# A change to a kernel

A Trainium2 kernel in raw Bass. Each change is traced through the code before it is run; then its result is given, and at the end why.

## The inputs

From the reference program:

~~~python
D_MODEL = 1024
BATCH = 1
SEQ = 256
DEPTH = 2
BRANCH_W = 512
N_BRANCH = 3
CONV_K = 3
POOL_WINDOWS = (2, 4, 8, 16)
N_POOL_GROUPS = 4
POOL_GROUP_W = BRANCH_W // N_POOL_GROUPS
N_HEADS = 8
N_KV_HEADS = 2
HEAD_DIM = 64
KV_W = N_KV_HEADS * HEAD_DIM
WINDOW = 128
BLOCK = 128
ROPE_THETA = 10000.0
NEG_INF = -1e30
D_FF = 3584
N_EXPERTS = 8
TOP_K = 2
D_FF_EXPERT = 1792
PLE_DIM = 256
EPS = 1e-6
OFF_CONV_C = BRANCH_W
OFF_CONV_U = 2 * BRANCH_W
OFF_POOL = 3 * BRANCH_W
OFF_Q = OFF_POOL + BRANCH_W
OFF_K = OFF_Q + N_HEADS * HEAD_DIM
OFF_V = OFF_K + KV_W
OFF_GATE = OFF_V + KV_W
D_IN = OFF_GATE + N_BRANCH * D_MODEL
kernel_name = 'hybrid_conv_pool_swa_moe_trunk'
_drawn_inputs = setup_inputs
def setup_inputs(seed: int = 0) -> dict:
    key = jax.random.key(seed)
    ks = jax.random.split(key, 24)
    def nrm(k, shape, scale):
        return jax.random.normal(k, shape, jnp.float32) * scale
    def gain(k, shape):
        return 1.0 + 0.01 * jax.random.normal(k, shape, jnp.float32)
    n_dense = (DEPTH + 1) // 2
    n_moe = DEPTH // 2
    return {
        'x': nrm(ks[0], (BATCH, SEQ, D_MODEL), 1.0),
        'p': nrm(ks[1], (DEPTH, BATCH, SEQ, PLE_DIM), 1.0),
        'positions': jnp.broadcast_to(jnp.arange(SEQ, dtype=jnp.int32), (BATCH, SEQ)),
        'norm_mix_g': gain(ks[2], (DEPTH, D_MODEL)),
        'w_in': nrm(ks[3], (DEPTH, D_MODEL, D_IN), D_MODEL ** -0.5),
        'conv_w': nrm(ks[4], (DEPTH, CONV_K, BRANCH_W), CONV_K ** -0.5),
        'pool_w': nrm(ks[5], (DEPTH, N_POOL_GROUPS, POOL_GROUP_W, POOL_GROUP_W), POOL_GROUP_W ** -0.5),
        'pool_scale': 1.0 + 0.1 * jax.random.normal(ks[6], (DEPTH, BRANCH_W), jnp.float32),
        'attn_sinks': nrm(ks[7], (DEPTH, N_HEADS), 1.0),
        'w_branch': nrm(ks[8], (DEPTH, N_BRANCH, BRANCH_W, D_MODEL), BRANCH_W ** -0.5),
        'w_out': nrm(ks[9], (DEPTH, D_MODEL, D_MODEL), D_MODEL ** -0.5),
        'norm_ffn_g': gain(ks[10], (DEPTH, D_MODEL)),
        'ffn_w_gu': nrm(ks[11], (n_dense, D_MODEL, 2 * D_FF), D_MODEL ** -0.5),
        'ffn_w_down': nrm(ks[12], (n_dense, D_FF, D_MODEL), D_FF ** -0.5),
        'moe_router': nrm(ks[13], (n_moe, D_MODEL, N_EXPERTS), D_MODEL ** -0.5),
        'moe_w_gu': nrm(ks[14], (n_moe, N_EXPERTS, D_MODEL, 2 * D_FF_EXPERT), D_MODEL ** -0.5),
        'moe_w_down': nrm(ks[15], (n_moe, N_EXPERTS, D_FF_EXPERT, D_MODEL), D_FF_EXPERT ** -0.5),
        'norm_ple_g': gain(ks[16], (DEPTH, D_MODEL)),
        'ple_w_proj': nrm(ks[17], (DEPTH, PLE_DIM, D_MODEL), PLE_DIM ** -0.5),
        'ple_w_gate': nrm(ks[18], (DEPTH, D_MODEL, D_MODEL), D_MODEL ** -0.5),
        'final_norm_g': gain(ks[19], (D_MODEL,)),
    }
def setup_inputs(seed=0):
    import zlib
    import numpy as np
    out = dict(_drawn_inputs(seed))
    spreads = {}
    factors = {'norm_mix_g': 2.716,
     'attn_sinks': 19.205,
     'norm_ffn_g': 13.046,
     'norm_ple_g': 200.0,
     'final_norm_g': 182.558,
     'p': 3.937,
     'ple_w_proj': 3.944,
     'ple_w_gate': 5.795}
    for name, (base, spread) in spreads.items():
        noise = np.random.default_rng([zlib.crc32(name.encode()), seed]).standard_normal(out[name].shape)
        drawn = base * np.exp(spread * noise) if base else spread * noise
        out[name] = __import__('jax').numpy.asarray(drawn.astype(out[name].dtype))
    for name, factor in factors.items():
        out[name] = (out[name] * factor).astype(out[name].dtype)
    return out
~~~

## The kernel

This version passes the check below. Parts that the changes do not touch are left out, as marked.

~~~python
from contextlib import ExitStack
import numpy as np
import concourse.bass as bass
from concourse import mybir
F32 = mybir.dt.float32
F32R = mybir.dt.float32r
I32 = mybir.dt.int32
U32 = mybir.dt.uint32
ALU = mybir.AluOpType
ACT = mybir.ActivationFunctionType
AX = mybir.AxisListType
P = 128
D = 1024
SEQ = 256
NB = SEQ // P
KD = D // P
DEPTH = 2
BW = 512
CH = BW // P
HEADS, KV_HEADS, HD = 8, 2, 64
HALF = HD // 2
D_FF = 3584
EXPERTS = 8
D_FFE = 1792
PLE = 256
EPS = 1e-6
NEG = -1e30
OFF_POOL, OFF_Q, OFF_K, OFF_GATE = 1536, 2048, 2560, 2816
RAW, SPLIT = 7, 3
TILE = 2048
BODY_F = 7
BODY_TILES = 3 * BODY_F
MIX, ATT, ATT_OUT = 2, 1, 11
PROJ_BANKS = (0, 2)
SCATTER_BANKS = (2, 0)
T_CHAN = 3
T_GATE = T_CHAN + 8
T_OUT = T_GATE + 18
FFN_BODIES = [D_FF // (256 * BODY_F), EXPERTS]
T_FFN = [T_OUT + 4, T_OUT + 5]
T_PROJ = [T_FFN[0] + BODY_TILES * FFN_BODIES[0], T_OUT + 4]
T_PLE = [T_PROJ[0] + 1, T_FFN[1] + BODY_TILES * FFN_BODIES[1]]
LAYER_T0 = [0, T_PLE[0] + 4]
N_TILES = LAYER_T0[1] + T_PLE[1] + 4
def swiglu_blocks(moe, kind, f):
    if moe:
        return (0,) if kind == "" else ()
    if f:
        return (0, 1) if kind == "" else ()
    return {"a": (), "b": (0,), "": (1,)}[kind]
# ... lines 51 to 72 left out
def turn_order(n):
    if n % 4 == 1:
        return [(b, half) for half in range(2) for b in range(NB)]
    return [(b, half) for b in range(NB) for half in range(2)]
def turn_bank(n, blk, half):
    return (6 + blk if half == 0 else 2 * blk) if n == 2 else (6, 4)[half] + blk
def trunk(nc, x, p, positions, norm_mix_g, w_in, conv_w, pool_w, pool_scale, attn_sinks, w_branch,
# ... lines 80 to 82 left out
    with ctx:
        def sb(name, shape, dt=F32):
            return ctx.enter_context(nc.sbuf_tensor(name, shape, dt))
        def sem(name):
            return ctx.enter_context(nc.semaphore(name))
        raw = sb("raw", [P, RAW, TILE])
        split = sb("split", [P, SPLIT, 2, TILE], F32R)
        X = sb("X", [P, NB, D])
        Y = sb("Y", [P, NB, D])
        M = sb("M", [P, NB, D])
# ... lines 93 to 125 left out
        ms = sb("ms", [P, NB, 2])
# ... lines 127 to 145 left out
        G = sb("G", [P, NB, P], F32R)
        GT = sb("GT", [P, SEQ], F32R)
# ... lines 148 to 165 left out
        ps = ctx.enter_context(nc.psum_tensor("ps", [P, 8, 512], F32))
# ... lines 167 to 176 left out
        ms_plus = sem("ms_plus")
        ms_ready, rstd_ready, y_ready = sem("ms_ready"), sem("rstd_ready"), sem("y_ready")
# ... lines 179 to 202 left out
        x_ffn = [sem(f"x_ffn{i}") for i in range(3)]
# ... lines 204 to 207 left out
        g_ready = [None] + [sem(f"g_ready{i}") for i in (1, 2)]
        route_done = [None] + [sem(f"route_done{i}") for i in (1, 2)]
        gT_ready = [None] + [sem(f"gT_ready{i}") for i in (1, 2)]
        ws_ready = [None] + [sem(f"ws_ready{i}") for i in (1, 2)]
        gathered = [None] + [sem(f"gathered{i}") for i in (1, 2)]
        xe_hi = [None] + [sem(f"xe_hi{i}") for i in (1, 2)]
        xe_lo = [None] + [sem(f"xe_lo{i}") for i in (1, 2)]
        ye_hi = [None] + [sem(f"ye_hi{i}") for i in (1, 2)]
        ye_lo = [None] + [sem(f"ye_lo{i}") for i in (1, 2)]
        scattered = [None] + [sem(f"scattered{i}") for i in (1, 2)]
        landed2 = [sem(f"landed2_{i}") for i in range(RAW)]
        hi_ready2, lo_ready2, tile_used2 = sem("hi_ready2"), sem("lo_ready2"), sem("tile_used2")
        stored = sem("stored")
        STREAMS = {1: (landed, hi_ready, lo_ready, tile_used),
                   2: (landed2, hi_ready2, lo_ready2, tile_used2)}
        def slot(t, s, n):
            return split[:, t % SPLIT, s, :].rearrange("p (k n) -> p k n", n=n)
        def raw_slot(t, n):
            return raw[:, t % RAW, :].rearrange("p (k n) -> p k n", n=n)
        def wait_product(eng, b, last, signal, n, t, i=0, per=0, stream=1):
            if b == last:
                eng.wait_ge(STREAMS[stream][3], t + 1 + i * per)
            else:
                eng.wait_ge(signal, n)
        def wait_half(eng, b, nh, signal, n0, t, i=0, per=0):
            if (b, nh) == (NB - 1, 1):
                eng.wait_ge(tile_used, t + 1 + i * per)
            else:
                eng.wait_ge(signal, n0 + 2 * b + nh + 1)
        def cols(nh):
            return slice(nh * 512, (nh + 1) * 512)
        def scores_of(u):
            return sc[:, :] if u % 3 == 2 else tmp[:, u % 3 * 512:(u % 3 + 1) * 512]
        def halves(a):
            return a.rearrange("p (h n) -> p h n", h=2)
        def two_banks(b0):
            return ps[:, b0:b0 + 2, :]
        block = ctx.enter_context(nc.Block())
        @block.sync
        def _(sp):
            def fetch(t, parts, i=0, per=0, stream=1):
                land, _, lo, _ = STREAMS[stream]
                if t >= RAW:
                    sp.wait_ge(lo, t - RAW + 1 + i * per)
                for dst, src in parts:
                    sp.dma_start(dst, src).then_inc(land[t % RAW], 32 // len(parts))
            def rows(w, k0, nk, c0, n):
                return w[k0 * P:(k0 + nk) * P, c0:c0 + n].rearrange("(k p) n -> p k n", p=P)
            def ffn(stream, t0, w_gu, w_down, d_ff, f0, i=0):
                j = 0
                for step, kind, f in body_schedule(False):
# ... lines 259 to 272 left out
                    j += 1
            def experts(stream, t0):
                with sp.Fori(0, EXPERTS) as e:
                    gu = moe_w_gu[0, bass.ds(e, 1)].rearrange("e k n -> (e k) n")
                    dn = moe_w_down[0, bass.ds(e, 1)].rearrange("e k n -> (e k) n")
                    ffn(stream, t0, gu, dn, D_FFE, 0, e)
            for b in range(NB):
                sp.dma_start(X[:, b, :], x[0, b * P:(b + 1) * P, :]).then_inc(x_in[b], 16)
            for l in range(DEPTH):
# ... lines 282 to 304 left out
                if l:
# ... lines 306 to 308 left out
                    with sp.If(more > 0):
# ... lines 310 to 312 left out
                        experts(2, BODY_TILES)
                        sp.wait_ge(lo_ready2, (EXPERTS + 1) * BODY_TILES)
                for i in range(4):
                    fetch(u + i, [(raw_slot(u + i, D), rows(ple_w_gate[l], 2 * i, 2, 0, D))])
# ... lines 317 to 323 left out
        def on_all(row):
            return row.broadcast_to([P, row.shape[-1]])
        @block.gpsimd
        def _(pool):
# ... lines 328 to 335 left out
            pool.iota(slot_row[:, :], pattern=[[1, P]], base=0, channel_multiplier=0,
                      allow_small_or_imprecise_dtypes=True).then_inc(consts, 1)
            pool.wait_ge(cstep, 3)
            pool.affine_select(out=ident[:, :], in_=ident[:, :], compare_op=ALU.not_equal, fill=1.0,
# ... lines 340 to 381 left out
                def chain(ins, n):
                    ins.then_inc(pool_step, 1)
                    pool.wait_ge(pool_step, n)
# ... lines 385 to 404 left out
            for l in range(DEPTH):
                for n in range(3):
                    if l and n == 2:
                        pool.wait_ge(logit_done, NB)
                        pool.memset(ye[:, :, :].bitcast(U32), 0).then_inc(ye_lo[1], 2)
                        pool.memset(GT[:, :].bitcast(U32), 0).then_inc(gT_ready[1], 1)
                    if n == 1:
# ... lines 412 to 419 left out
        def _(act):
            def split_hi(t, i=0, per=0, stream=1):
                land, hi, _, used = STREAMS[stream]
                visits = BODY_TILES // RAW if per else 0
                act.wait_ge(land[t % RAW], 32 * (t // RAW + 1) + i * (32 * visits))
                if t >= SPLIT:
                    act.wait_ge(used, t - SPLIT + 1 + i * per)
                act.activation(split[:, t % SPLIT, 0, :], raw[:, t % RAW, :], ACT.Copy).then_inc(hi, 1)
            def turn_hi(n, places=None):
                for at, (b, half) in enumerate(turn_order(n)):
                    if places is None or at in places:
                        act.wait_ge(turned, 4 * n + at + 1)
                        act.activation(hT[:, 0, 4 * half:4 * half + 4, b * P:(b + 1) * P],
                                       ps[:, turn_bank(n, b, half), :].rearrange("p (k n) -> p k n", k=4),
                                       ACT.Copy).then_inc(hT_hi, 1)
            def mean_square(b, nh, ready, count):
                act.wait_ge(ready, count)
                act.activation(Y[:, b, cols(nh)], X[:, b, cols(nh)], ACT.Square, scale=D ** -0.5,
                               accum_out=ms[:, b, nh:nh + 1]).then_inc(ms_ready, 1)
            def yn_hi_of(b):
                act.wait_ge(y_ready, 2 * (NB * 4 + b + 1))
                act.activation(yn[:, 0, b], Y[:, b, :], ACT.Copy).then_inc(yn_hi, 1)
            def proj_out_of(l, b):
                wait_half(act, b, 1, proj_done, 3 * l, LAYER_T0[l] + T_PROJ[l])
                act.activation(halves(M[:, b, :]), two_banks(PROJ_BANKS[b]), ACT.Copy
                               ).then_inc(proj_out, 1)
            def p_hi(l, bank):
                act.wait_ge(p_turned, l + 1)
                act.activation(pT[:, 0], ps[:, bank, :].rearrange("p (k n) -> p k n", k=2), ACT.Copy
                               ).then_inc(pT_hi, 1)
            def softmax_exp(l, u):
                nh, n = (4, P) if u < 2 else (2, SEQ)
                h0 = 4 * u if u < 2 else 2 * (u - 2)
                act.wait_ge(masked, 6 * l + u + 1)
                for h in range(nh):
                    s = scores_of(u)[:, h * n:(h + 1) * n]
                    act.activation(s, s, ACT.Exp, bias=nmx[:, u % 2, h:h + 1],
                                   accum_out=den[:, u % 2, h:h + 1])
                act.activation(esk[:, u % 2, 0:nh], esk[:, u % 2, 0:nh], ACT.Exp).then_inc(exped, 1)
            def body(s, nb, moe, t0, i, last_split):
                stream = 2 if s == 2 else 1
                aT = aT_moe if moe else aT_dense
                j = 0
                for step, kind, f in body_schedule(moe):
                    if step == "swiglu" or (step == "tile" and kind == "b"):
                        for b in swiglu_blocks(moe, kind, f):
                            wait_product(act, b, nb - 1, gu_done, f + 1 + i * BODY_F,
                                         t0 + (3 * f if f else 1), i, BODY_TILES, stream)
                            bank = 4 + (f % 2 if moe else b)
                            act.activation(sg[:, b, 0:256], ps[:, bank, 0:256], ACT.Silu
                                           ).then_inc(silu_ready[s], 1)
                    if step == "tile":
                        if j + 2 < BODY_TILES + last_split:
                            split_hi(t0 + j + 2, i, BODY_TILES, stream)
                        j += 1
                    elif step == "turn":
                        act.wait_ge(a_turned[s], f + 1 + i * BODY_F)
                        act.activation(aT[:, f % 2, 0], ps[:, 6 + f % 2, 0:nb * SEQ].rearrange(
                            "p (k n) -> p k n", k=2), ACT.Copy).then_inc(aT_hi[s], 1)
                    elif step == "route":
                        act.wait_ge(route_done[s], 1 + i)
                        act.activation(GT[:, :], ps[:, 2, 0:SEQ], ACT.Copy).then_inc(gT_ready[s], 1)
                    elif step == "gather":
                        gather_hi(s, 2 + i * 2)
                    elif step == "close" and moe:
                        act.wait_ge(STREAMS[stream][3], t0 + BODY_TILES + i * BODY_TILES)
                        act.wait_ge(ws_ready[s], 1 + i)
                        for nh in range(2):
                            act.activation(ye[:, 0, nh * 512:(nh + 1) * 512], ps[:, nh, :], ACT.Copy,
                                           scale=w_slot[:, 0:1]).then_inc(ye_hi[s], 1)
            def gather_hi(s, n):
                for half in range(2):
                    act.wait_ge(gathered[s], n + half + 1)
                    act.activation(xe[:, 0, 4 * half:4 * half + 4, :],
                                   ps[:, 2 + half, :].rearrange("p (k n) -> p k n", k=4), ACT.Copy
                                   ).then_inc(xe_hi[s], 1)
            def experts(s, t0):
                gather_hi(s, 0)
                if s == 2:
                    act.wait_ge(tile_used, LAYER_T0[1] + T_PLE[1])
                    act.sem_inc(hi_ready2, BODY_TILES)
                    for t in range(2):
                        split_hi(BODY_TILES + t, stream=2)
                with act.Fori(0, EXPERTS - 1) as e:
                    body(s, 1, True, t0, e, 2)
                body(s, 1, True, t0, EXPERTS - 1, 0)
            act.dma_start(pos_i[:, :], positions[0].rearrange("(b p) -> p b", p=P),
                          allow_slow_non_contiguous=True).then_inc(pos_in, 16)
            act.dma_start(freq[:, :], on_all(inv_freq)).then_inc(pos_in, 16)
            act.dma_start(g_row[:, :], on_all(gains[0])).then_inc(g_first, 16)
# ... lines 510 to 520 left out
            for l in range(DEPTH):
# ... lines 522 to 586 left out
                split_hi(t0 + T_OUT + 5)
                if l:
                    yn_hi_of(0)
                for nh in range(2):
                    mean_square(1, nh, x_out, 4 * l + nh + 3)
                turn_hi(4 * l + 2, (2, 3))
                if l == 0:
                    with act.Fori(0, FFN_BODIES[0]) as i:
                        body(0, NB, False, t0 + T_FFN[0], i, 2)
                    added, seen, halved = x_ffn[0], 1 + 4 * (FFN_BODIES[0] - 1), True
                else:
                    yn_hi_of(1)
                    proj_out_of(1, 0)
                    proj_out_of(1, 1)
                    act.wait_ge(sel_ready, 2)
                    act.activation(wts[:, :, 1:2], wts[:, :, 0:1], ACT.Exp).then_inc(route_step, 1)
                    split_hi(t0 + T_OUT + 6)
                    experts(1, t0 + T_FFN[1])
                    added, seen, halved = x_ffn[1], 1 + NB * EXPERTS, False
                u = t0 + T_PLE[l]
                if l:
                    act.wait_ge(routed, 1)
                    more = act.value_load(more_i[0:1, 0:1], min_val=0, max_val=1)
                    with act.If(more > 0):
                        experts(2, BODY_TILES)
                        act.wait_ge(tile_used2, (EXPERTS + 1) * BODY_TILES)
                        act.wait_ge(x_ffn[2], 1 + NB * (EXPERTS + 1))
                if l:
                    split_hi(u)
                for nh in range(2):
                    mean_square(0, nh, added, seen + (nh + 1 if halved else 1))
                if l == 0:
                    split_hi(u + 1)
                for nh in range(2):
                    mean_square(1, nh, added, seen + (nh + 3 if halved else 2))
                if l:
                    split_hi(u + 1)
                if l == 0:
                    proj_out_of(0, 0)
                turn_hi(4 * l + 3, (0, 1))
                if l == 0:
                    proj_out_of(0, 1)
                turn_hi(4 * l + 3, (2, 3))
                split_hi(u + 2)
                split_hi(u + 3)
# ... lines 632 to 647 left out
        def _(dve):
            done = [0]
            def chain(ins):
                done[0] += 1
                ins.then_inc(dve_step, 1)
                dve.wait_ge(dve_step, done[0])
            def split_lo(t, i=0, per=0, stream=1):
                _, hi, lo, _ = STREAMS[stream]
                dve.wait_ge(hi, t + 1 + i * per)
                dve.tensor_tensor(split[:, t % SPLIT, 1, :], raw[:, t % RAW, :],
                                  split[:, t % SPLIT, 0, :].bitcast(F32), ALU.subtract).then_inc(lo, 1)
            def norm(n, b):
                if n:
                    dve.wait_ge(g_in, 16 * n)
                else:
                    dve.wait_ge(g_first, 16)
                dve.wait_ge(rstd_ready, NB * n + b + 1)
                for nh in range(2):
                    dve.scalar_tensor_tensor(out=Y[:, b, cols(nh)], in0=X[:, b, cols(nh)],
                                             scalar=rstd[:, b:b + 1], in1=g_row[:, cols(nh)],
                                             op0=ALU.mult, op1=ALU.mult).then_inc(y_ready, 1)
            def turn_lo(n, places=None):
                for at, (b, half) in enumerate(turn_order(n)):
                    if places is None or at in places:
                        dve.wait_ge(hT_hi, 4 * n + at + 1)
                        ks = slice(4 * half, 4 * half + 4)
                        dve.tensor_tensor(hT[:, 1, ks, b * P:(b + 1) * P],
                                          ps[:, turn_bank(n, b, half), :].rearrange("p (k n) -> p k n", k=4),
                                          hT[:, 0, ks, b * P:(b + 1) * P].bitcast(F32), ALU.subtract
                                          ).then_inc(hT_lo, 1)
            def yn_lo_of(b):
                dve.wait_ge(yn_hi, b + 1)
                dve.tensor_tensor(yn[:, 1, b], Y[:, b, :], yn[:, 0, b].bitcast(F32), ALU.subtract
                                  ).then_inc(yn_lo, 1)
            def p_lo(l, bank):
                dve.wait_ge(pT_hi, l + 1)
                dve.tensor_tensor(pT[:, 1], ps[:, bank, :].rearrange("p (k n) -> p k n", k=2),
                                  pT[:, 0].bitcast(F32), ALU.subtract).then_inc(pT_lo, 1)
            def add_half_to_x(b, nh, bank, signal):
                dve.tensor_tensor(X[:, b, cols(nh)], ps[:, bank, :], X[:, b, cols(nh)], ALU.add
                                  ).then_inc(signal, 1)
            def add_to_x(b, b0, signal):
                dve.tensor_tensor(halves(X[:, b, :]), two_banks(b0), halves(X[:, b, :]), ALU.add
                                  ).then_inc(signal, 1)
# ... lines 692 to 708 left out
            def take_probs(l, u):
                dve.wait_ge(pr_turned, 6 * l + u + 1)
                dve.tensor_copy(prT[:, :, :], ps[:, 7, :].rearrange("p (c n) -> p c n", c=4)
                                ).then_inc(prT_ready, 1)
# ... lines 713 to 729 left out
            def scale_probs(l, u):
                nh = 4 if u < 2 else 2
                dve.wait_ge(exped, 6 * l + u + 1)
                chain(dve.tensor_tensor(rden[:, 0:nh], den[:, u % 2, 0:nh], esk[:, u % 2, 0:nh], ALU.add))
                chain(dve.reciprocal(rden[:, 0:nh], rden[:, 0:nh]))
                s3 = scores_of(u).rearrange("p (h n) -> p h n", h=nh)
                for h in range(nh):
                    ins = dve.tensor_scalar(s3[:, h, :], s3[:, h, :], rden[:, h:h + 1], None, ALU.mult)
                ins.then_inc(probs, 1)
            def build_g(s, col, signal):
                for b in range(NB):
                    ins = dve.tensor_scalar(G[:, b, :], slot_row[:, :], rank[:, b, bass.ds(col, 1)], None,
                                            ALU.is_equal)
                ins.then_inc(signal, 1)
            def gather_lo(s, n):
                for half in range(2):
                    dve.wait_ge(xe_hi[s], n + half + 1)
                    ks = slice(4 * half, 4 * half + 4)
                    dve.tensor_tensor(xe[:, 1, ks, :], ps[:, 2 + half, :].rearrange("p (k n) -> p k n", k=4),
                                      xe[:, 0, ks, :].bitcast(F32), ALU.subtract).then_inc(xe_lo[s], 1)
            def body(s, nb, moe, t0, i, last_split):
                stream = 2 if s == 2 else 1
                aT = aT_moe if moe else aT_dense
                j = 0
                for step, kind, f in body_schedule(moe):
                    if step == "swiglu" or (step == "tile" and kind == "b"):
                        for b in swiglu_blocks(moe, kind, f):
                            dve.wait_ge(silu_ready[s], nb * f + b + 1 + i * (nb * BODY_F))
                            bank = 4 + (f % 2 if moe else b)
                            dve.tensor_tensor(tmp[:, b * 256:(b + 1) * 256], ps[:, bank, 256:512],
                                              sg[:, b, 0:256], ALU.mult).then_inc(act_ready[s], 1)
                    if step == "tile":
                        if j + 2 < BODY_TILES + last_split:
                            split_lo(t0 + j + 2, i, BODY_TILES, stream)
                        j += 1
                    elif step == "turn":
                        dve.wait_ge(aT_hi[s], f + 1 + i * BODY_F)
                        dve.tensor_tensor(aT[:, f % 2, 1], ps[:, 6 + f % 2, 0:nb * SEQ].rearrange(
                            "p (k n) -> p k n", k=2), aT[:, f % 2, 0].bitcast(F32), ALU.subtract
                            ).then_inc(aT_lo[s], 1)
                    elif step == "scatter":
                        dve.wait_ge(scattered[s], f + 1 + i * NB)
                        add_to_x(f, SCATTER_BANKS[f], x_ffn[s])
                    elif step == "route":
                        dve.wait_ge(gT_ready[s], 2 + i)
                        dve.tensor_copy(w_slot[:, :], ps[:, 2, SEQ:SEQ + 1]).then_inc(ws_ready[s], 1)
                        build_g(s, i + 1 + (EXPERTS if s == 2 else 0), g_ready[s])
                    elif step == "gather":
                        gather_lo(s, 2 + i * 2)
                    elif step == "close" and moe:
                        for nh in range(2):
                            dve.wait_ge(ye_hi[s], nh + 1 + i * 2)
                            cols = slice(nh * 512, (nh + 1) * 512)
                            dve.scalar_tensor_tensor(out=ye[:, 1, cols], in0=ps[:, nh, :],
                                                     scalar=w_slot[:, 0:1], in1=ye[:, 0, cols].bitcast(F32),
                                                     op0=ALU.mult, op1=ALU.subtract).then_inc(ye_lo[s], 1)
                    elif step == "close":
                        for b in range(nb):
                            for nh in range(2):
                                wait_half(dve, b, nh, down_done, 3 * i, t0 + BODY_TILES - 1, i, BODY_TILES)
                                add_half_to_x(b, nh, 2 * b + nh, x_ffn[s])
            def experts(s, t0):
                dve.sem_inc(x_ffn[s], 1)
                if s == 2:
                    dve.memset(ye[:, :, :].bitcast(U32), 0).then_inc(ye_lo[s], 2)
                    dve.memset(GT[:, :].bitcast(U32), 0).then_inc(gT_ready[s], 1)
                    build_g(s, EXPERTS, g_ready[s])
                    gather_lo(s, 0)
                    dve.sem_inc(lo_ready2, BODY_TILES)
                    for t in range(2):
                        split_lo(BODY_TILES + t, stream=2)
                with dve.Fori(0, EXPERTS - 1) as e:
                    body(s, 1, True, t0, e, 2)
                body(s, 1, True, t0, EXPERTS - 1, 0)
                for b in range(NB):
                    dve.wait_ge(scattered[s], EXPERTS * NB + b + 1)
                    add_to_x(b, SCATTER_BANKS[b], x_ffn[s])
            PI = float(np.pi)
            def parts(value, bits, count):
                got = []
                for _ in range(count):
                    e = int(np.floor(np.log2(abs(value))))
                    q = 2.0 ** (e - bits + 1)
                    got.append(float(np.floor(value / q) * q))
                    value -= got[-1]
                return got
# ... lines 816 to 820 left out
            def take_off(period, bits, count):
                chain(dve.tensor_scalar(turns[:, 0], ang[:, 0], 1.0 / period, 12582912.0, ALU.mult, ALU.add))
                chain(dve.tensor_scalar(turns[:, 0], turns[:, 0], -12582912.0, None, ALU.add))
                for part in parts(period, bits, count):
                    chain(dve.scalar_tensor_tensor(out=ang[:, 0], in0=turns[:, 0], scalar=-part, in1=ang[:, 0],
                                                   op0=ALU.mult, op1=ALU.add))
# ... lines 827 to 842 left out
            for l in range(DEPTH):
# ... lines 844 to 952 left out
                if l == 0:
                    dve.sem_inc(x_ffn[0], 1)
                    with dve.Fori(0, FFN_BODIES[0]) as i:
                        body(0, NB, False, t0 + T_FFN[0], i, 2)
                    dve.wait_ge(x_ffn[0], 1 + 4 * FFN_BODIES[0])
                else:
                    dve.wait_ge(logit_done, NB)
# ... lines 960 to 1001 left out
                        chain(dve.scalar_tensor_tensor(out=comb[:, b, 0:EXPERTS], in0=hot[:, b, 1, :],
                                                       scalar=wts[:, b, 3:4], in1=comb[:, b, 0:EXPERTS],
                                                       op0=ALU.mult, op1=ALU.add))
                    chain(dve.tensor_copy(comb[:, :, EXPERTS:], comb[:, :, 0:EXPERTS]))
                    experts(1, t0 + T_FFN[1])
                    more = dve.value_load(more_i[0:1, 0:1], min_val=0, max_val=1)
                    with dve.If(more > 0):
                        experts(2, BODY_TILES)
                        dve.wait_ge(tile_used2, (EXPERTS + 1) * BODY_TILES)
                        dve.wait_ge(x_ffn[2], 1 + NB * (EXPERTS + 1))
                    dve.wait_ge(x_ffn[1], 1 + NB * (EXPERTS + 1))
                u = t0 + T_PLE[l]
                if l:
                    split_lo(u)
                norm(3 * l + 2, 0)
                if l == 0:
                    split_lo(u + 1)
                norm(3 * l + 2, 1)
                turn_lo(4 * l + 3, (0, 1))
                if l:
# ... lines 1022 to 1043 left out
        def _(pe):
            def product(dst, lh, rh, start, stop):
                pe.matmul(dst, lh[0], rh[0], start=start, stop=False)
                pe.matmul(dst, lh[0], rh[1], start=False, stop=False)
                return pe.matmul(dst, lh[1], rh[0], start=False, stop=stop)
            def pair(buf, *index):
                return [buf[(slice(None), s) + index] for s in range(2)]
            def tile_pair(t, n, k, cols):
                return [slot(t, s, n)[:, k, cols] for s in range(2)]
            def turn(n, src, ready, places=None):
                for at, (b, half) in enumerate(turn_order(n)):
                    if places is None or at in places:
                        pe.wait_ge(*ready(b, half))
                        for k in range(4):
                            ins = pe.transpose(ps[:, turn_bank(n, b, half), k * P:(k + 1) * P],
                                               src[:, b, (4 * half + k) * P:(4 * half + k + 1) * P],
                                               ident[:, :])
                        ins.then_inc(turned, 1)
            def y_of(n):
                return lambda b, half: (y_ready, 2 * (NB * n + b) + half + 1)
            def turn_p(l, bank):
                pe.wait_ge(p_in[l], 16)
                for k in range(2):
                    for b in range(NB):
                        ins = pe.transpose(ps[:, bank, k * SEQ + b * P:k * SEQ + (b + 1) * P],
                                           p_sb[:, b, k * P:(k + 1) * P], ident[:, :])
                ins.then_inc(p_turned, 1)
            def tokens(b):
                return slice(b * P, (b + 1) * P)
            def wide(t, tiles, n_tiles, lhs, banks, ready, done=None, between=None):
                for b in range(NB):
                    for condition in ready(b):
                        pe.wait_ge(*condition)
                    for i in tiles:
                        if b == 0:
                            pe.wait_ge(lo_ready, t + i + 1)
                        for nh in range(2):
                            for k in range(2):
                                ins = product(ps[:, banks[b] + nh, :], pair(lhs, 2 * i + k, tokens(b)),
                                              tile_pair(t + i, D, k, slice(nh * 512, (nh + 1) * 512)),
                                              i == 0 and k == 0, i == n_tiles - 1 and k == 1)
                                if between and b == NB - 1 and i == tiles[-1] and nh == 1 and k == 0:
                                    between()
                            if done is not None and i == tiles[-1] and (b, nh) != (NB - 1, 1):
                                ins.then_inc(done, 1)
                        if b == NB - 1:
                            ins.then_inc(tile_used, 1)
# ... lines 1091 to 1104 left out
            def att_turn(l, u):
                pe.wait_ge(probs, 6 * l + u + 1)
                if u:
                    pe.wait_ge(prT_ready, 6 * l + u)
                for i in range(4):
                    ins = pe.transpose(ps[:, 7, i * P:(i + 1) * P], scores_of(u)[:, i * P:(i + 1) * P],
                                       ident[:, :])
                ins.then_inc(pr_turned, 1)
# ... lines 1113 to 1130 left out
            def first_chunk(t0, i):
                for b in range(NB):
                    for half in range(2):
                        pe.wait_ge(hT_lo, 8 + 2 * b + half + 1)
                        if b == 0:
                            pe.wait_ge(lo_ready, t0 + half + 1 + i * BODY_TILES)
                        for k in range(4):
                            ins = product(ps[:, 4 + b, :], pair(hT, 4 * half + k, tokens(b)),
# ... lines 1139 to 1147 left out
            def turn_chunk(s, nb, f, i):
                pe.wait_ge(act_ready[s], nb * (f + 1) + i * (nb * BODY_F))
                for k in range(2):
                    for b in range(nb):
                        ins = pe.transpose(ps[:, 6 + f % 2, (k * nb + b) * P:(k * nb + b + 1) * P],
                                           tmp[:, b * 256 + k * P:b * 256 + (k + 1) * P], ident[:, :])
                ins.then_inc(a_turned[s], 1)
            def body(s, nb, moe, t0, i):
# ... lines 1156 to 1160 left out
                for step, kind, f in body_schedule(moe):
# ... lines 1162 to 1165 left out
                    elif step == "tile":
                        t = t0 + j
                        pe.wait_ge(lo, t + 1 + i * BODY_TILES)
                        if kind in "ab":
                            k0 = 0 if kind == "a" else 4
                            if moe and f == 0:
                                pe.wait_ge(xe_lo[s], (1 if kind == "a" else 2) + i * 2)
                            for b in range(nb):
                                bank = 4 + (f % 2 if moe else b)
                                if kind == "a" and moe and f >= 2:
                                    pe.wait_ge(act_ready[s], f - 1 + i * BODY_F)
                                if kind == "a" and not moe and f >= 1:
                                    pe.wait_ge(act_ready[s], nb * (f - 1) + b + 1 + i * (nb * BODY_F))
                                for k in range(4):
                                    for m, (sl, sr) in enumerate(((0, 0), (0, 1), (1, 0))):
# ... lines 1181 to 1186 left out
                        else:
                            pe.wait_ge(aT_lo[s], f + 1 + i * BODY_F)
                            if f == 0:
                                pe.wait_ge(x_ffn[s], 1 + NB + i * NB if moe else 1 + i * 4)
                            for b in range(nb):
                                for nh in range(2):
                                    for k in range(2):
                                        for m, (sl, sr) in enumerate(((0, 0), (0, 1), (1, 0))):
                                            ins = pe.matmul(ps[:, 2 * b + nh, :],
                                                            aT[:, f % 2, sl, k, tokens(b)],
                                                            slot(t, sr, D)[:, k, nh * 512:(nh + 1) * 512],
                                                            start=f == 0 and k + m == 0,
                                                            stop=f == BODY_F - 1 and k == 1 and m == 2)
                                    if f == BODY_F - 1 and not moe and (b, nh) != (nb - 1, 1):
                                        ins.then_inc(down_done, 1)
                                if f == BODY_F - 2 and b < nb - 1:
                                    turn_chunk(s, nb, f + 1, i)
                        ins.then_inc(used, 1)
                        j += 1
                    elif step == "turn":
                        if f < BODY_F - 1 or moe:
                            turn_chunk(s, nb, f, i)
                    elif step == "scatter":
                        if f == 0:
                            pe.wait_ge(ye_lo[s], 2 + i * 2)
                            pe.wait_ge(xe_lo[s], 2 + i * 2)
                            pe.wait_ge(gT_ready[s], 1 + i)
                        scatter(s, f, NB * i + f)
                    elif step == "route":
                        pe.wait_ge(x_ffn[s], 1 + NB + i * NB)
                        for b in range(NB):
                            pe.transpose(ps[:, 2, tokens(b)], G[:, b, :].bitcast(F32), ident[:, :])
                        for b in range(NB):
                            ins = pe.matmul(ps[:, 2, SEQ:SEQ + 1], G[:, b, :].bitcast(F32),
                                            comb[:, b, bass.ds(i + (EXPERTS if s == 2 else 0), 1)],
                                            start=b == 0, stop=b == NB - 1)
                        ins.then_inc(route_done[s], 1)
                    elif step == "gather":
                        pe.wait_ge(g_ready[s], 2 + i)
                        pe.wait_ge(gT_ready[s], 2 + i)
                        gather(s)
            def scatter(s, b, n):
                bank = SCATTER_BANKS[b]
                for nh in range(2):
                    for k in range(2):
                        ins = pe.matmul(ps[:, bank + nh, :], GT[:, tokens(b)], ye[:, k, nh * 512:(nh + 1) * 512],
                                        start=k == 0, stop=k == 1)
                ins.then_inc(scattered[s], 1)
            def gather(s):
                for k in range(KD):
                    for m, (b, part) in enumerate(((0, 0), (0, 1), (1, 0), (1, 1))):
                        ins = pe.matmul(ps[:, 2 + k // 4, k % 4 * P:(k % 4 + 1) * P],
                                        yn[:, part, b, k * P:(k + 1) * P], G[:, b, :],
                                        start=m == 0, stop=m == 3)
                    if k % 4 == 3:
                        ins.then_inc(gathered[s], 1)
            def logits(b):
                pe.wait_ge(hT_lo, 24 + 2 * (b + 1))
                for k in range(KD):
                    for s in range(2):
                        ins = pe.matmul(ps[:, 6, b * 2 * EXPERTS:(b + 1) * 2 * EXPERTS],
                                        hT[:, s, k, tokens(b)],
                                        router_split[:, k].rearrange("p s e -> p (s e)"),
                                        start=k + s == 0, stop=k + s == KD)
                ins.then_inc(logit_done, 1)
            def experts(s, t0):
                pe.wait_ge(g_ready[s], 1)
                if s == 1:
                    pe.wait_ge(yn_lo, NB)
                gather(s)
                with pe.Fori(0, EXPERTS) as e:
                    body(s, 1, True, t0, e)
                pe.wait_ge(ye_lo[s], 2 * (EXPERTS + 1))
                pe.wait_ge(gT_ready[s], EXPERTS + 1)
                pe.wait_ge(xe_lo[s], 2 * (EXPERTS + 1))
                for b in range(NB):
                    scatter(s, b, EXPERTS * NB + b)
            def proj_part(b, nh):
                t = LAYER_T0[1] + T_PROJ[1]
                if b + nh == 0:
                    pe.wait_ge(lo_ready, t + 1)
                if nh == 0:
                    pe.wait_ge(x_out, 4 + 2 * (b + 1))
                for k in range(2):
                    ins = product(ps[:, PROJ_BANKS[b] + nh, :], pair(pT, k, tokens(b)),
                                  tile_pair(t, D, k, slice(nh * 512, (nh + 1) * 512)), k == 0, k == 1)
                ins.then_inc(tile_used if b and nh else proj_done, 1)
            pe.wait_ge(consts, 9)
            turn(0, Y, y_of(0))
            for l in range(DEPTH):
# ... lines 1277 to 1394 left out
                else:
                    pe.wait_ge(sel_ready, 1)
                    pe.matmul(ps[:, 6, 64:80], below[:, :], sel[:, :, :].rearrange("p b e -> p (b e)"),
                              start=True, stop=False)
                    pe.matmul(ps[:, 6, 72:80], ones[:, :], sel[:, 0, :], start=False, stop=True)
                    pe.matmul(ps[:, 6, 80:88], ones[:, :], sel[:, 0, :], start=True, stop=False)
                    pe.matmul(ps[:, 6, 80:88], ones[:, :], sel[:, 1, :], start=False, stop=True
                              ).then_inc(rank_done, 1)
                    pe.wait_ge(proj_out, 2 * NB)
                    experts(1, t0 + T_FFN[1])
                    more = pe.value_load(more_i[0:1, 0:1], min_val=0, max_val=1)
                    with pe.If(more > 0):
                        pe.wait_ge(x_ffn[1], 1 + NB * (EXPERTS + 1))
                        pe.sem_inc(tile_used2, BODY_TILES)
                        experts(2, BODY_TILES)
                        pe.wait_ge(x_ffn[2], 1 + NB * (EXPERTS + 1))
                u = t0 + T_PLE[l]
                if l == 0:
                    wide(t0 + T_PROJ[0], (0,), 1, pT, PROJ_BANKS,
                         lambda b: [(x_ffn[0], 1 + 4 * (FFN_BODIES[0] - 1) + 2 * b + 2)], proj_done)
                turn(4 * l + 3, Y, y_of(3 * l + 2))
                wide(u, (0, 1), 4, hT, (0, 2),
                     lambda b: [(hT_lo, 16 * l + 12 + 2 * b + 1), (proj_out, NB * l + b + 1)])
                if l == 0:
                    turn_p(1, 6)
# ... lines 1420 to 1423 left out
_INS = ["x", "p", "positions", "norm_mix_g", "w_in", "conv_w", "pool_w", "pool_scale", "attn_sinks",
        "w_branch", "w_out", "norm_ffn_g", "ffn_w_gu", "ffn_w_down", "moe_router", "moe_w_gu",
        "moe_w_down", "norm_ple_g", "ple_w_proj", "ple_w_gate", "final_norm_g"]
def kernel(**inputs):
# ... lines 1428 to 1433 left out
    args = [nc.dram_tensor(f"{n}_dram", a.shape, mybir.dt.from_np(a.dtype), kind="ExternalInput").ap()
            for n, a in arrays.items()]
    out = nc.dram_tensor("out_dram", (1, SEQ, D), F32, kind="ExternalOutput").ap()
# ... lines 1437 to 1440 left out
~~~

## The check

Each version is built for the chip and then run in the instruction-level simulator with its race detector on. The run must end, and the outputs must be finite and agree with the reference within bounds. A version can fail by a data race, a semaphore race, a deadlock, NaN or inf, wrong values, a read of memory that it has not written, or a refusal by the build. The simulator fills memory that was never written with NaN and refuses most reads of bytes that still belong to an earlier tile.

## Change 1, to the kernel above

~~~diff
--- before.py
+++ after.py
@@ -214,6 +214,7 @@
         xe_lo = [None] + [sem(f"xe_lo{i}") for i in (1, 2)]
         ye_hi = [None] + [sem(f"ye_hi{i}") for i in (1, 2)]
         ye_lo = [None] + [sem(f"ye_lo{i}") for i in (1, 2)]
+        half_down = [None] + [sem(f"half_down{i}") for i in (1, 2)]
         scattered = [None] + [sem(f"scattered{i}") for i in (1, 2)]
         landed2 = [sem(f"landed2_{i}") for i in range(RAW)]
         hi_ready2, lo_ready2, tile_used2 = sem("hi_ready2"), sem("lo_ready2"), sem("tile_used2")
@@ -482,9 +483,12 @@
                     elif step == "gather":
                         gather_hi(s, 2 + i * 2)
                     elif step == "close" and moe:
-                        act.wait_ge(STREAMS[stream][3], t0 + BODY_TILES + i * BODY_TILES)
                         act.wait_ge(ws_ready[s], 1 + i)
                         for nh in range(2):
+                            if nh:
+                                act.wait_ge(STREAMS[stream][3], t0 + BODY_TILES + i * BODY_TILES)
+                            else:
+                                act.wait_ge(half_down[s], 1 + i)
                             act.activation(ye[:, 0, nh * 512:(nh + 1) * 512], ps[:, nh, :], ACT.Copy,
                                            scale=w_slot[:, 0:1]).then_inc(ye_hi[s], 1)
             def gather_hi(s, n):
@@ -593,7 +597,6 @@
                 if l == 0:
                     with act.Fori(0, FFN_BODIES[0]) as i:
                         body(0, NB, False, t0 + T_FFN[0], i, 2)
-                    added, seen, halved = x_ffn[0], 1 + 4 * (FFN_BODIES[0] - 1), True
                 else:
                     yn_hi_of(1)
                     proj_out_of(1, 0)
@@ -602,7 +605,6 @@
                     act.activation(wts[:, :, 1:2], wts[:, :, 0:1], ACT.Exp).then_inc(route_step, 1)
                     split_hi(t0 + T_OUT + 6)
                     experts(1, t0 + T_FFN[1])
-                    added, seen, halved = x_ffn[1], 1 + NB * EXPERTS, False
                 u = t0 + T_PLE[l]
                 if l:
                     act.wait_ge(routed, 1)
@@ -610,16 +612,18 @@
                     with act.If(more > 0):
                         experts(2, BODY_TILES)
                         act.wait_ge(tile_used2, (EXPERTS + 1) * BODY_TILES)
-                        act.wait_ge(x_ffn[2], 1 + NB * (EXPERTS + 1))
-                if l:
+                        act.wait_ge(x_ffn[2], 1 + NB * EXPERTS + 4)
+                if l == 0:
+                    for nh in range(2):
+                        mean_square(0, nh, x_ffn[0], 1 + 4 * (FFN_BODIES[0] - 1) + nh + 1)
+                    split_hi(u + 1)
+                    for nh in range(2):
+                        mean_square(1, nh, x_ffn[0], 1 + 4 * (FFN_BODIES[0] - 1) + nh + 3)
+                else:
+                    for b in range(NB):
+                        for nh in range(2):
+                            mean_square(b, nh, x_ffn[1], 1 + NB * EXPERTS + 2 * nh + b + 1)
                     split_hi(u)
-                for nh in range(2):
-                    mean_square(0, nh, added, seen + (nh + 1 if halved else 1))
-                if l == 0:
-                    split_hi(u + 1)
-                for nh in range(2):
-                    mean_square(1, nh, added, seen + (nh + 3 if halved else 2))
-                if l:
                     split_hi(u + 1)
                 if l == 0:
                     proj_out_of(0, 0)
@@ -801,9 +805,10 @@
                 with dve.Fori(0, EXPERTS - 1) as e:
                     body(s, 1, True, t0, e, 2)
                 body(s, 1, True, t0, EXPERTS - 1, 0)
-                for b in range(NB):
-                    dve.wait_ge(scattered[s], EXPERTS * NB + b + 1)
-                    add_to_x(b, SCATTER_BANKS[b], x_ffn[s])
+                for nh in range(2):
+                    for b in range(NB):
+                        dve.wait_ge(scattered[s], EXPERTS * NB + 2 * nh + b + 1)
+                        add_half_to_x(b, nh, SCATTER_BANKS[b] + nh, x_ffn[s])
             PI = float(np.pi)
             def parts(value, bits, count):
                 got = []
@@ -1008,8 +1013,8 @@
                     with dve.If(more > 0):
                         experts(2, BODY_TILES)
                         dve.wait_ge(tile_used2, (EXPERTS + 1) * BODY_TILES)
-                        dve.wait_ge(x_ffn[2], 1 + NB * (EXPERTS + 1))
-                    dve.wait_ge(x_ffn[1], 1 + NB * (EXPERTS + 1))
+                        dve.wait_ge(x_ffn[2], 1 + NB * EXPERTS + 4)
+                    dve.wait_ge(x_ffn[1], 1 + NB * EXPERTS + 4)
                 u = t0 + T_PLE[l]
                 if l:
                     split_lo(u)
@@ -1199,6 +1204,8 @@
                                                             stop=f == BODY_F - 1 and k == 1 and m == 2)
                                     if f == BODY_F - 1 and not moe and (b, nh) != (nb - 1, 1):
                                         ins.then_inc(down_done, 1)
+                                    if f == BODY_F - 1 and moe and nh == 0:
+                                        ins.then_inc(half_down[s], 1)
                                 if f == BODY_F - 2 and b < nb - 1:
                                     turn_chunk(s, nb, f + 1, i)
                         ins.then_inc(used, 1)
@@ -1211,7 +1218,7 @@
                             pe.wait_ge(ye_lo[s], 2 + i * 2)
                             pe.wait_ge(xe_lo[s], 2 + i * 2)
                             pe.wait_ge(gT_ready[s], 1 + i)
-                        scatter(s, f, NB * i + f)
+                        scatter(s, f)
                     elif step == "route":
                         pe.wait_ge(x_ffn[s], 1 + NB + i * NB)
                         for b in range(NB):
@@ -1225,9 +1232,9 @@
                         pe.wait_ge(g_ready[s], 2 + i)
                         pe.wait_ge(gT_ready[s], 2 + i)
                         gather(s)
-            def scatter(s, b, n):
+            def scatter(s, b, halves=(0, 1)):
                 bank = SCATTER_BANKS[b]
-                for nh in range(2):
+                for nh in halves:
                     for k in range(2):
                         ins = pe.matmul(ps[:, bank + nh, :], GT[:, tokens(b)], ye[:, k, nh * 512:(nh + 1) * 512],
                                         start=k == 0, stop=k == 1)
@@ -1256,11 +1263,12 @@
                 gather(s)
                 with pe.Fori(0, EXPERTS) as e:
                     body(s, 1, True, t0, e)
-                pe.wait_ge(ye_lo[s], 2 * (EXPERTS + 1))
                 pe.wait_ge(gT_ready[s], EXPERTS + 1)
                 pe.wait_ge(xe_lo[s], 2 * (EXPERTS + 1))
-                for b in range(NB):
-                    scatter(s, b, EXPERTS * NB + b)
+                for nh in range(2):
+                    pe.wait_ge(ye_lo[s], 2 * EXPERTS + nh + 1)
+                    for b in range(NB):
+                        scatter(s, b, (nh,))
             def proj_part(b, nh):
                 t = LAYER_T0[1] + T_PROJ[1]
                 if b + nh == 0:
@@ -1404,10 +1412,10 @@
                     experts(1, t0 + T_FFN[1])
                     more = pe.value_load(more_i[0:1, 0:1], min_val=0, max_val=1)
                     with pe.If(more > 0):
-                        pe.wait_ge(x_ffn[1], 1 + NB * (EXPERTS + 1))
+                        pe.wait_ge(x_ffn[1], 1 + NB * EXPERTS + 4)
                         pe.sem_inc(tile_used2, BODY_TILES)
                         experts(2, BODY_TILES)
-                        pe.wait_ge(x_ffn[2], 1 + NB * (EXPERTS + 1))
+                        pe.wait_ge(x_ffn[2], 1 + NB * EXPERTS + 4)
                 u = t0 + T_PLE[l]
                 if l == 0:
                     wide(t0 + T_PROJ[0], (0,), 1, pT, PROJ_BANKS,
~~~

### Trace

1. Hunks in order.
 - New semaphores `half_down[1]`, `half_down[2]`.
 - ACT `close`: the `tile_used` wait moves to `nh == 1`; `nh == 0` waits `half_down[s] >= 1 + i`. Touches PSUM banks 0 and 1 and `ye[:, 0]`.
 - ACT layer tail: `added/seen/halved` removed; the `x_ffn[2]` target becomes `1 + NB*EXPERTS + 4`; the mean squares are rewritten; in layer 1 `split_hi(u)` moves behind them.
 - DVE `experts`: four half adds replace two block adds; `scattered` targets change.
 - DVE and PE: final `x_ffn` targets change.
 - PE `body`: `half_down` is incremented at f = 6, nh = 0.
 - PE `scatter`: the unused `n` is dropped and `halves` added; the final scatter runs half by half with a `ye_lo` wait for each half.

2. Does `half_down` mean bank 0 is complete? For moe, nb = 1, so `ps[:, 2*b + nh, :]` is bank 0 for nh = 0 and bank 1 for nh = 1. At f = 6, nh = 0, `ins` is the matmul with k = 1, m = 2 and `stop` true, the last write of bank 0 in that body. The Trainium skill says matmuls start and complete in program order and that an engine-attached update fires on completion. One increment per body gives 1, 2, ..., 8. ACT waits 1 at i = 0, 4 at i = 3, and 8 in the peeled call with i = 7. `used` goes on the nh = 1 instruction, so no instruction gets both signals. Counts agree.

3. While ACT reads bank 0, PE writes bank 1. The PSUM page of the Trainium skill makes a collision a matter of bank and quadrant, so two banks are safe. ACT reads bank 1 only after `STREAMS[stream][3] >= t0 + 21 + 21*i`, the old condition. DVE touches bank 0 after `ye_hi >= 1 + 2i`, when ACT has finished there; ACT may then be in bank 1 alone.

4. Did the removed early `tile_used` wait also protect `ye` from being overwritten under a running scatter? ACT now writes `ye[:, 0, 0:512]` earlier. The scatter in body i reads the previous expert's `ye`: it waits `ye_lo >= 2 + 2i`, which is 2 (the memset) at i = 0. Where it stands in `body_schedule` is left out, but the f = 0 down tile waits `x_ffn[s] >= 1 + NB + i*NB`, which is 3 at i = 0 and needs both adds of that body, hence both of its scatters. So the scatters finish before the down matmuls of f = 0, long before `half_down`. DVE writes `ye[:, 1]` after `ye_hi`, later still. `w_slot` stays behind `ws_ready >= 1 + i`.

5. Can PE overwrite bank 0 or 1 too soon in the next body? `scatter(s, 1)` writes banks 0 and 1, and the f = 0 scatter first waits `ye_lo >= 2 + 2i`: at body 1 that is 4, both DVE reads of expert 0. The condition is unchanged and closes this.

6. Final scatter. `ye_lo` is 2 from the memset, plus 2 for each of eight experts, 18 in all. For nh = 0 PE waits 17: the last expert's `ye[:, 1, 0:512]` is written, and ACT's high part precedes it through `ye_hi`. PE writes bank 2, then bank 0. DVE's increment to 17 came on its read of bank 0, and ACT's read was earlier, so bank 0 is free. ACT or DVE may still read bank 1, which PE does not touch yet. For nh = 1 the wait is 18 and banks 3 and 1 follow. Banks 2 and 3 held gather output, covered by `xe_lo >= 18`, and the route result in bank 2 by `gT_ready >= 9` and by DVE taking `w_slot` before its later signals.
 Could other increments meet 17? On stream 1 the pool memset gives 2 at once and DVE at most 16. DVE alone cannot reach 17, so 2 + 15 is the only sum. On stream 2 DVE makes all of them in order.

7. Signals back to DVE. Body scatters still signal once each, at the last nh: 16. The final ones signal 17 (b0, nh0, bank 2), 18 (b1, nh0, bank 0), 19 (b0, nh1, bank 3), 20 (b1, nh1, bank 1). DVE waits `16 + 2*nh + b + 1`: 17, 18, 19, 20 in the same nh-outer order, and adds from `SCATTER_BANKS[b] + nh`: 2, 0, 3, 1. The `[P, 512]` operands have matching shapes, with one PSUM input. DVE reads a bank PE has finished while PE writes another.

8. Is the old X value visible to the half adds? A same-engine read-after-write is not safe by issue order alone. Body 7's adds raise `x_ffn` to 17; PE waits `1 + 2 + 14 = 17` at its f = 0 down tile before the final scatters, so `scattered >= 17` carries their completion. The four half adds touch disjoint columns.

9. `x_ffn`: 1 + 16 + 4 = 21, and `1 + NB*EXPERTS + 4` is 21. Every printed final wait uses it. ACT's mean squares wait `17 + 2*nh + b + 1`: (0,0) 18, (0,1) 20, (1,0) 19, (1,1) 21. The increments are (0,0) 18, (1,0) 19, (0,1) 20, (1,1) 21. All match. Layer 0 computes the old targets, 5 + nh + 1 and 5 + nh + 3. Order among `ms_ready` increments stays b-outer.

10. Could moving `split_hi(u)` behind the mean squares block? ACT waits for 21, all from DVE adds inside `experts(1, ...)`, before DVE's `split_lo(u)`. Those adds need only PE scatters, and PE needs `ye_lo` from `close`. No cycle appears. `norm` follows `split_lo(u)`, which waits for `hi_ready`; ACT reaches that split after the squares. The peeled body has `last_split` 0, so tile u is still split exactly once.

11. Second stream. PE waits `x_ffn[1] >= 21` before its gather reuses banks 2 and 3. DVE's memset of `ye` and `GT` follows its wait `scattered[1] >= 20`, so the last reads are complete. X's later adds follow PE signals after that wait. If the branch is skipped, PE's `turn` waits for `y_ready`, and `wide` for `hT_lo`; both follow all adds.

12. Names: `halves` as a parameter shadows the outer helper only inside `scatter`, which does not call it. No printed call passes `n`, and no printed line still reads `added`. Two semaphores are added; the full list is partly left out. Hidden users of `x_ffn` or `scattered`, if any, cannot be judged.

13. The riskiest new access is PE's bank 0 write in the final nh = 0 scatter, beside reads of the last expert's halves; `pe.wait_ge(ye_lo[s], 2 * EXPERTS + nh + 1)` closes it. The early ACT read of bank 0 is closed by `half_down`. No fault was found; the forecast is that the version passes.

Verdict before the run: it passes the check (chance of passing: 91 in 100).

### Result

The version passed the check.

## Why change 1 passed

A near version failed with a data race:

~~~text
RaceCondition: Single-core race (core 0)
READ(ms) without proper synchronization with prior op WRITE(ms) which is Activation instruction #650, but this READ is only synchronized with Activation instructions through #649.
Prior Instruction I-2513 : ACT Activation wait:S[x_ffn1]>=20 out=[dt.float32@Y_set+512:[[2048, 128], [1, 512]], dt.float32@ms_set+1:[[4, 128], [1, 1]]] in=[dt.float32@X_set+512:[[2048, 128], [1, 512]], 0, 0.03125, 0] func=ActivationFunctionType.Square  update:S[ms_ready]++1
[cut]
~~~

From that version to this one:

~~~diff
--- before.py
+++ after.py
@@ -621,8 +621,7 @@
                         mean_square(1, nh, x_ffn[0], 1 + 4 * (FFN_BODIES[0] - 1) + nh + 3)
                 else:
-                    mean_square(0, 0, x_ffn[1], 1 + NB * EXPERTS + 1)
-                    mean_square(1, 0, x_ffn[1], 1 + NB * EXPERTS + 2)
                     for b in range(NB):
-                        mean_square(b, 1, x_ffn[1], 1 + NB * EXPERTS + b + 3)
+                        for nh in range(2):
+                            mean_square(b, nh, x_ffn[1], 1 + NB * EXPERTS + 2 * nh + b + 1)
                     split_hi(u)
                     split_hi(u + 1)
~~~

The change could most easily have broken at the order of the four layer-1 mean squares. Each does `.then_inc(ms_ready, 1)` on one shared counter, so a reader's count names a position in ACT's queue, not a half of `ms`. The passing loop `for b in range(NB): for nh in range(2): mean_square(b, nh, ...)` puts both halves of block 0 first. Its `x_ffn[1]` waits are 18, 20, 19, 21.

The near version issued (0,0), (1,0), (0,1), (1,1). Its message names the write `wait:S[x_ffn1]>=20 out=[... ms_set+1]`, which is `ms[:, 0, 1]`: 1 + 16 + 0 + 3 = 20, third in that order, Activation #650. The reader was ordered only through #649, which the order makes `mean_square(1, 0, ...)`. The second increment therefore no longer covered both halves of block 0.

The reader's own wait is left out; that it takes block 0 after two increments is likely, from the message. The rule comes from code and message. The `x_ffn` targets match the half adds in either version.

On a chip. No chip run of this version is shown, and a pass in the simulator leaves that open.

The trace in hindsight. The forecast was right. Step 9 carries the case: "Order among `ms_ready` increments stays b-outer", beside recounted targets 18, 20, 19, 21. It does not say which reader depends on that order, and step 13 ranks the bank 0 scatter as the riskiest access instead.

Step 10 is false in a detail: "ACT waits for 21, all from DVE adds". Of the 21, one is `dve.sem_inc(x_ffn[s], 1)` and 20 are adds; its conclusion stands.

Step 4 leans on the left-out `body_schedule` but closes through the printed `x_ffn` wait. Step 12's doubt about hidden users of `x_ffn` or `scattered` is settled for the simulator by the pass. The second stream's branch may not have been taken; no printed result shows it.

To carry over. When a change splits or reorders the instructions that raise one counting semaphore, check which piece each count stands for at its readers, besides checking each instruction's own wait target.
